# Rotary stage double-buffered and split across steps, its table load moved to the sync queue, and the forget-gate chain and cumulative sum rescheduled

A Trainium2 kernel in raw Bass, reviewed for correctness before it was run.

## The reference

~~~python
import math
import jax, jax.numpy as jnp
from jax import lax
import numpy as np
D_MODEL = 1024
BATCH = 1
SEQ = 512
DEPTH = 1
HEAD_DIM = 64
FOX_HEADS = 8
SWA_Q_HEADS = 8
SWA_KV_HEADS = 2
SWA_GROUP = SWA_Q_HEADS // SWA_KV_HEADS
WINDOW = 128
Q_BLOCK = 128
ROPE_THETA = 10000.0
D_FF = -(-8 * D_MODEL // (3 * 256)) * 256
DEEPNORM_ALPHA = (2 * DEPTH) ** 0.25
DEEPNORM_BETA = (8 * DEPTH) ** -0.25
LN_EPS = 1e-5
FOX_W = FOX_HEADS * HEAD_DIM
SWA_QW = SWA_Q_HEADS * HEAD_DIM
SWA_KVW = SWA_KV_HEADS * HEAD_DIM
IN_COLS = 3 * FOX_W + FOX_HEADS + SWA_QW + 2 * SWA_KVW + 2 * D_MODEL
kernel_name = "fox_swa_sink_gated_hybrid_deepnorm"
def layer_norm(x, g, b):
    xf = x.astype(jnp.float32)
    mu = jnp.mean(xf, axis=-1, keepdims=True)
    var = jnp.mean(jnp.square(xf - mu), axis=-1, keepdims=True)
    y = (xf - mu) * lax.rsqrt(var + LN_EPS)
    return (y * g.astype(jnp.float32) + b.astype(jnp.float32)).astype(x.dtype)
def apply_rope(x, pos):
    half = x.shape[-1] // 2
    inv_freq = ROPE_THETA ** (-jnp.arange(0, half, dtype=jnp.float32) / half)
    ang = pos[:, None] * inv_freq[None, :]
    cos = jnp.cos(ang)[None, :, None, :]
    sin = jnp.sin(ang)[None, :, None, :]
    xf = x.astype(jnp.float32)
    x1, x2 = xf[..., :half], xf[..., half:]
    out = jnp.concatenate([x1 * cos - x2 * sin, x2 * cos + x1 * sin], axis=-1)
    return out.astype(x.dtype)
def forgetting_attention(q, k, v, log_f):
    B, S, H, dh = q.shape
    nb = S // Q_BLOCK
    scale = 1.0 / math.sqrt(dh)
    c = jnp.cumsum(log_f, axis=1)
    cT = jnp.transpose(c, (0, 2, 1))
    qb = jnp.transpose(q.reshape(B, nb, Q_BLOCK, H, dh), (1, 0, 2, 3, 4))
    cb = jnp.transpose(c.reshape(B, nb, Q_BLOCK, H), (1, 0, 3, 2))
    kpos = jnp.arange(S)
    def one_block(args):
        qi, ci, i = args
        s = jnp.einsum('bqhd,bkhd->bhqk', qi, k, preferred_element_type=jnp.float32) * scale
        bias = ci[..., :, None] - cT[:, :, None, :]
        qpos = i * Q_BLOCK + jnp.arange(Q_BLOCK)
        mask = kpos[None, :] <= qpos[:, None]
        logits = jnp.where(mask[None, None], s + bias, -jnp.inf)
        p = jax.nn.softmax(logits, axis=-1)
        return jnp.einsum('bhqk,bkhd->bqhd', p.astype(v.dtype), v)
    out = lax.map(one_block, (qb, cb, jnp.arange(nb)))
    return jnp.transpose(out, (1, 0, 2, 3, 4)).reshape(B, S, H, dh)
def sliding_window_sink_attention(q, k, v, sinks):
    B, S, Hq, dh = q.shape
    W = WINDOW
    nb = S // W
    scale = 1.0 / math.sqrt(dh)
    qb = q.reshape(B, nb, W, SWA_KV_HEADS, SWA_GROUP, dh)
    def banded(t):
        tb = t.reshape(B, nb, W, SWA_KV_HEADS, dh)
        prev = jnp.concatenate([jnp.zeros_like(tb[:, :1]), tb[:, :-1]], axis=1)
        return jnp.concatenate([prev, tb], axis=2)
    kk, vv = banded(k), banded(v)
    s = jnp.einsum('bnqhgd,bnkhd->bnhgqk', qb, kk, preferred_element_type=jnp.float32) * scale
    i = jnp.arange(W)[:, None]
    j = jnp.arange(2 * W)[None, :]
    diff = W + i - j
    key_abs = jnp.arange(nb)[:, None, None] * W + j[None] - W
    mask = (diff >= 0)[None] & (diff < WINDOW)[None] & (key_abs >= 0)
    s = jnp.where(mask[None, :, None, None], s, -jnp.inf)
    sink = sinks.astype(jnp.float32).reshape(SWA_KV_HEADS, SWA_GROUP)[None, None, :, :, None, None]
    m = jnp.maximum(jnp.max(s, axis=-1, keepdims=True), sink)
    e = jnp.exp(s - m)
    denom = jnp.sum(e, axis=-1, keepdims=True) + jnp.exp(sink - m)
    p = e / denom
    out = jnp.einsum('bnhgqk,bnkhd->bnqhgd', p.astype(v.dtype), vv)
    return out.reshape(B, S, Hq, dh)
def hybrid_mixer(x, w_in, b_forget, attn_sinks, w_o_fox, w_o_swa, w_out):
    B, S, _ = x.shape
    proj = jnp.einsum('bsd,dc->bsc', x, w_in)
    sizes = [FOX_W, FOX_W, FOX_W, FOX_HEADS, SWA_QW, SWA_KVW, SWA_KVW, D_MODEL, D_MODEL]
    idx = list(np.cumsum(sizes)[:-1])
    q_f, k_f, v_f, f_logit, q_s, k_s, v_s, g_f, g_s = jnp.split(proj, idx, axis=-1)
    log_f = jax.nn.log_sigmoid((f_logit + b_forget).astype(jnp.float32))
    o_f = forgetting_attention(q_f.reshape(B, S, FOX_HEADS, HEAD_DIM),
                               k_f.reshape(B, S, FOX_HEADS, HEAD_DIM),
                               v_f.reshape(B, S, FOX_HEADS, HEAD_DIM), log_f)
    o_f = jnp.einsum('bsc,cd->bsd', o_f.reshape(B, S, FOX_W), w_o_fox)
    pos = jnp.arange(S, dtype=jnp.float32)
    qs = apply_rope(q_s.reshape(B, S, SWA_Q_HEADS, HEAD_DIM), pos)
    ks = apply_rope(k_s.reshape(B, S, SWA_KV_HEADS, HEAD_DIM), pos)
    o_s = sliding_window_sink_attention(qs, ks, v_s.reshape(B, S, SWA_KV_HEADS, HEAD_DIM), attn_sinks)
    o_s = jnp.einsum('bsc,cd->bsd', o_s.reshape(B, S, SWA_QW), w_o_swa)
    merged = jax.nn.sigmoid(g_f) * o_f + jax.nn.sigmoid(g_s) * o_s
    return jnp.einsum('bsd,de->bse', merged, w_out)
def swiglu_ffn(x, w_gate, w_up, w_down):
    h = jax.nn.silu(jnp.einsum('bsd,df->bsf', x, w_gate)) * jnp.einsum('bsd,df->bsf', x, w_up)
    return jnp.einsum('bsf,fd->bsd', h, w_down)
def setup_inputs(seed: int = 0) -> dict:
    key = jax.random.key(seed)
    ks = jax.random.split(key, 16)
    L = DEPTH
    nrm = jax.random.normal
    x = nrm(ks[0], (BATCH, SEQ, D_MODEL), jnp.float32)
    col_scale = jnp.concatenate([
        jnp.ones((2 * FOX_W,), jnp.float32),
        jnp.full((FOX_W,), DEEPNORM_BETA, jnp.float32),
        jnp.ones((FOX_HEADS + SWA_QW + SWA_KVW,), jnp.float32),
        jnp.full((SWA_KVW,), DEEPNORM_BETA, jnp.float32),
        jnp.ones((2 * D_MODEL,), jnp.float32)])
    w_in = nrm(ks[1], (L, D_MODEL, IN_COLS), jnp.float32) * (D_MODEL ** -0.5) * col_scale
    b_forget = 1.0 + 0.1 * nrm(ks[2], (L, FOX_HEADS), jnp.float32)
    attn_sinks = 0.5 * nrm(ks[3], (L, SWA_Q_HEADS), jnp.float32)
    w_o_fox = nrm(ks[4], (L, FOX_W, D_MODEL), jnp.float32) * (FOX_W ** -0.5)
    w_o_swa = nrm(ks[5], (L, SWA_QW, D_MODEL), jnp.float32) * (SWA_QW ** -0.5)
    w_out = nrm(ks[6], (L, D_MODEL, D_MODEL), jnp.float32) * (D_MODEL ** -0.5) * DEEPNORM_BETA
    ln1_g = 1.0 + 0.02 * nrm(ks[7], (L, D_MODEL), jnp.float32)
    ln1_b = 0.02 * nrm(ks[8], (L, D_MODEL), jnp.float32)
    w_gate = nrm(ks[9], (L, D_MODEL, D_FF), jnp.float32) * (D_MODEL ** -0.5)
    w_up = nrm(ks[10], (L, D_MODEL, D_FF), jnp.float32) * (D_MODEL ** -0.5)
    w_down = nrm(ks[11], (L, D_FF, D_MODEL), jnp.float32) * (D_FF ** -0.5) * DEEPNORM_BETA
    ln2_g = 1.0 + 0.02 * nrm(ks[12], (L, D_MODEL), jnp.float32)
    ln2_b = 0.02 * nrm(ks[13], (L, D_MODEL), jnp.float32)
    return {"x": x, "w_in": w_in, "b_forget": b_forget, "attn_sinks": attn_sinks,
            "w_o_fox": w_o_fox, "w_o_swa": w_o_swa, "w_out": w_out,
            "ln1_g": ln1_g, "ln1_b": ln1_b, "w_gate": w_gate, "w_up": w_up,
            "w_down": w_down, "ln2_g": ln2_g, "ln2_b": ln2_b}
def reference(x, w_in, b_forget, attn_sinks, w_o_fox, w_o_swa, w_out,
              ln1_g, ln1_b, w_gate, w_up, w_down, ln2_g, ln2_b):
    h = x
    for l in range(DEPTH):
        mix = hybrid_mixer(h, w_in[l], b_forget[l], attn_sinks[l], w_o_fox[l], w_o_swa[l], w_out[l])
        h = layer_norm(DEEPNORM_ALPHA * h + mix, ln1_g[l], ln1_b[l])
        ff = swiglu_ffn(h, w_gate[l], w_up[l], w_down[l])
        h = layer_norm(DEEPNORM_ALPHA * h + ff, ln2_g[l], ln2_b[l])
    return h
_drawn_inputs = setup_inputs
def setup_inputs(seed=0):
    import zlib
    import numpy as np
    out = dict(_drawn_inputs(seed))
    spreads = {}
    factors = {'b_forget': 64.0,
     'attn_sinks': 31.676,
     'ln1_g': 2.756,
     'ln1_b': 2.87,
     'ln2_g': 8.362,
     'ln2_b': 7.942}
    for name, (base, spread) in spreads.items():
        noise = np.random.default_rng([zlib.crc32(name.encode()), seed]).standard_normal(out[name].shape)
        drawn = base * np.exp(spread * noise) if base else spread * noise
        out[name] = __import__('jax').numpy.asarray(drawn.astype(out[name].dtype))
    for name, factor in factors.items():
        out[name] = (out[name] * factor).astype(out[name].dtype)
    return out
~~~

## The kernel before

This version passed the check below.

Parts that the change does not touch are left out, as marked.

~~~python
from contextlib import ExitStack
import numpy as np
import concourse.bass as bass
from concourse import mybir
ALU = mybir.AluOpType
ACT = mybir.ActivationFunctionType
F32 = mybir.dt.float32
F32R = mybir.dt.float32r
BF16 = mybir.dt.bfloat16
AX_X = mybir.AxisListType.X
P = 128
SEQ = 512
D = 1024
D_FF = 2816
HD = 64
HEADS = 8
FOX_W = HEADS * HD
KV_W = 2 * HD
ALPHA = 2.0 ** 0.25
LN_EPS = 1e-5
SCALE = 1.0 / HD ** 0.5
NEG = -1.0e30
TB = SEQ // P
KC = D // P
FT = D_FF // P
N_KS = 0
N_QS = (1, 2, 4, 5)
N_VF = 3
N_QF = 6
N_KF = 10
N_V = 14
N_G = 18
N_WO = 34
N_WOUT = 42
N_FF = 50
N_DN = N_FF + 2 * FT
SLABS = N_DN + FT
VF_W = KV_W + HEADS
FIRST = 4
RAW = 2
SPL = 4
AHEAD = SPL - 1
PART = (slice(0, D // 2), slice(D // 2, D))
LAST_LN = 2 * TB - 1
WOUT_TAIL = 4
DN_TAIL = 4
ROPE_SLABS = (N_KS, *N_QS)
ROPE_BANKS = (7, 0, 6, 5, 1)
POOL_LO = (N_FF, N_FF + 1, N_FF + 2)
UNITS = 16
V_BANKS = (2, 3, 4, 7)
WOUT_BANKS = ((6, 7), (0, 1), (2, 3), (4, 5))
DN_BANKS = ((2, 3), (4, 5), (6, 7), (0, 1))
FF_BANKS = ((6, 7), (0, 1))
O_BANK = 1
def unit_step(a):
    return 6 + a if a < 8 else 19 + a - 8
def units_at(n, stage):
    return [a for a in range(UNITS) if unit_step(a) + stage == n]
def proj_bank(n):
    if n in ROPE_SLABS:
        return ROPE_BANKS[ROPE_SLABS.index(n)]
    if n < N_V:
        return 0 if n % 2 else 7
# ... lines 65 to 75 left out
def probT_parts_before(a):
    return sum(len(pt_parts(b)) for b in range(a))
def half(g):
    return slice(g * HD, (g + 1) * HD)
def unit_place(a):
    u = a % 8
    return u // 2, u % 2
def program(nc, xT, x, slabs, vf_slab, rope, sel, b_forget, sinks, ln1_g, ln1_b, ln2_g, ln2_b, out):
    ctx = ExitStack()
    with ctx:
# ... lines 86 to 88 left out
        def sem(name):
            return ctx.enter_context(nc.semaphore(name))
        xh = at("xh", 0, [P, KC, SEQ], F32R)
        xl = at("xl", 16, [P, KC, SEQ], F32R)
        mh = at("mh", 0, [P, KC, SEQ], F32R)
        ml = at("ml", 16, [P, KC, SEQ], F32R)
        ah = at("ah", 0, [P, SPL, SEQ], F32R)
        al = at("al", 8, [P, SPL, SEQ], F32R)
        sg = at("sg", 16, [P, 2, SEQ])
        ln2p = at("ln2p", 20, [P, 2, D])
        x_raw = at("x_raw", 32, [P, KC, SEQ])
        q_s = at("q_s", 32, [P, HEADS, SEQ], F32R)
        kh_s = at("kh_s", 48, [P, 2, SEQ], F32R)
        kl_s = at("kl_s", 52, [P, SEQ], F32R)
        v_s = at("v_s", 54, [P, TB, 2, 2 * HD], F32R)
        rope1 = at("rope1", 58, [P, SEQ])
        rope2 = at("rope2", 60, [P, SEQ])
        rope3 = at("rope3", 62, [P, SEQ])
        gates = at("gates", 32, [P, KC, 2, SEQ])
        hTh = at("hTh", 32, [P, KC, SEQ], F32R)
        hTl = at("hTl", 48, [P, KC, SEQ], F32R)
        kh_f = at("kh_f", 64, [P, HEADS, SEQ], F32R)
        kl_f = at("kl_f", 80, [P, 4, SEQ], F32R)
        q_f = at("q_f", 88, [P, HEADS, SEQ], F32R)
        v_f = at("v_f", 104, [P, TB, HEADS, 2 * HD], F32R)
        o_f = at("o_f", 88, [P, 4, 2, SEQ], F32R)
        o_s = at("o_s", 120, [P, 4, 2, SEQ], F32R)
        res = at("res", 64, [P, TB, D])
# ... lines 117 to 142 left out
        sink_sb = at("sink_sb", 204.875, [P, HEADS])
        fg = at("fg", 205, [P, 10, TB * HEADS])
        c_hi = at("c_hi", 206.25, [P, TB * HEADS], F32R)
        nmax = at("nmax", 206.375, [P, 2, 4])
# ... lines 147 to 150 left out
        stats = at("stats", 206.6875, [P, 2, 12])
        mv = at("mv", 206.8125, [P, 2, 2])
        rstd = at("rstd", 206.84375, [P, 2, 4])
        eps_sb = at("eps_sb", 206.90625, [P, 1])
        warm = at("warm", 206.9375, [P, 1])
        ps = ctx.enter_context(nc.psum_tensor("ps", [P, 8, 512], F32))
        x_landed = [sem(f"x_landed{c}") for c in range(KC)]
        part_landed = [sem(f"part_landed{k}") for k in range(4)]
        part_hi = sem("part_hi")
        part_lo = sem("part_lo")
        first_landed = {n: sem(f"first_landed{n}") for n in range(2, FIRST)}
        slab_landed = [sem(f"slab_landed{r}") for r in range(RAW)]
        small_landed = sem("small_landed")
        res_landed = sem("res_landed")
        ln2_landed = sem("ln2_landed")
        consts_made = sem("consts_made")
        x_hi = sem("x_hi")
        x_lo = sem("x_lo")
        hi_ready = sem("hi_ready")
        lo_ready = sem("lo_ready")
        slab_done = sem("slab_done")
        rope_rot = sem("rope_rot")
        rope_cos = sem("rope_cos")
        rope_sin = sem("rope_sin")
        rope_sum = sem("rope_sum")
        rope_hi = sem("rope_hi")
        rope_done = sem("rope_done")
        vs_taken = sem("vs_taken")
        qk_hi = sem("qk_hi")
# ... lines 180 to 182 left out
        gate_taken = sem("gate_taken")
        fg_dve = sem("fg_dve")
        fg_act = sem("fg_act")
        cum_done = sem("cum_done")
# ... lines 187 to 238 left out
        def width_of(n):
            return KC * VF_W if n == N_VF else D
        block = ctx.enter_context(nc.Block())
        @block.sync
        def _(sp):
            def load(n):
                if n < FIRST:
                    src = vf_slab if n == N_VF else slabs[n]
                    sp.dma_start(first_raw[:, n, 0:width_of(n)], src).then_inc(first_landed[n], 16)
                else:
                    sp.dma_start(raw[:, (n % RAW) * D:(n % RAW + 1) * D], slabs[n - 1])\
                        .then_inc(slab_landed[n % RAW], 16)
            for c in range(KC):
                sp.dma_start(x_raw[:, c, :], xT[c]).then_inc(x_landed[c], 16)
                if c < 2:
                    sp.dma_start(first_raw[:, 0, PART[c]], slabs[0][:, PART[c]]).then_inc(part_landed[c], 16)
            for q in range(2):
                sp.dma_start(first_raw[:, 1, PART[q]], slabs[1][:, PART[q]]).then_inc(part_landed[2 + q], 16)
            for n in range(2, FIRST + RAW):
                load(n)
            with sp.Fori(0, (SLABS - FIRST - RAW) // RAW) as i:
                for r in range(RAW):
                    n = FIRST + RAW + r
                    sp.wait_ge(lo_ready, i * RAW + (n - RAW + 1))
                    sp.dma_start(raw[:, (n % RAW) * D:(n % RAW + 1) * D],
                                 slabs[bass.ds(i * RAW + (n - 1), 1)].rearrange("a p n -> (a p) n"))\
                        .then_inc(slab_landed[n % RAW], 16)
            for t in range(TB):
                for half in range(2):
                    sp.wait_ge((ln_left, ln_right)[half], TB + t + 1)
                    cols = slice(512 * half, 512 * half + 512)
                    sp.dma_start(out[t * P:(t + 1) * P, cols], res[:, t, cols]).then_inc(out_landed, 16)
            sp.wait_ge(out_landed, 16 * 2 * TB)
        @block.gpsimd
        def _(pool):
            pool.memset(ident[:, :], 0.0).then_inc(consts_made, 1)
            pool.memset(ones[:, :], 1.0).then_inc(consts_made, 1)
            pool.memset(mask_b[:, :], 0.0).then_inc(consts_made, 1)
            pool.memset(stack[:, :, :], 1.0).then_inc(consts_made, 1)
            pool.wait_ge(consts_made, 4)
            pool.affine_select(out=ident[:, :], in_=ident[:, :], compare_op=ALU.not_equal, fill=1.0,
                               base=0, pattern=[[-1, P]], channel_multiplier=1).then_inc(consts_made, 1)
            pool.affine_select(out=tri[:, :], in_=ones[:, :], compare_op=ALU.is_ge, fill=0.0,
                               base=0, pattern=[[1, P]], channel_multiplier=-1).then_inc(consts_made, 1)
            pool.affine_select(out=mask_b[:, 0:P], in_=mask_b[:, 0:P], compare_op=ALU.is_gt, fill=NEG,
                               base=0, pattern=[[1, P]], channel_multiplier=-1).then_inc(consts_made, 1)
            pool.affine_select(out=mask_b[:, P:2 * P], in_=mask_b[:, P:2 * P], compare_op=ALU.is_ge, fill=NEG,
                               base=0, pattern=[[-1, P]], channel_multiplier=1).then_inc(consts_made, 1)
            pool.wait_ge(consts_made, 8)
            pool.tensor_copy(ident_b[:, :], ident[:, :]).then_inc(consts_made, 1)
            pool.memset(eps_sb[:, :], LN_EPS).then_inc(consts_made, 1)
            pool.wait_ge(x_landed[KC - 1], 16)
            pool.dma_start(cs[:, :, :], rope).then_inc(small_landed, 16)
            pool.dma_start(sel_sb[:, :], sel).then_inc(small_landed, 16)
            pool.dma_start(bf_sb[:, :], b_forget.partition_broadcast(P)).then_inc(small_landed, 16)
            pool.dma_start(sink_sb[:, :], sinks.partition_broadcast(P)).then_inc(small_landed, 16)
            for k in range(len(ROPE_SLABS)):
                pool.wait_ge(rope_rot, k + 1)
                if k == 0:
                    pool.wait_ge(small_landed, 64)
                pool.tensor_tensor(rope3[:, :], rope2[:, :], cs[:, 1, :], ALU.mult).then_inc(rope_sin, 1)
            pool.wait_ge(pv_done, UNITS)
            pool.dma_start(res[:, :, :], x.rearrange("(t p) d -> p t d", p=P)).then_inc(res_landed, 16)
            pool.dma_start(ln1p[:, 0, :], ln1_g.partition_broadcast(P)).then_inc(res_landed, 16)
            pool.dma_start(ln1p[:, 1, :], ln1_b.partition_broadcast(P)).then_inc(res_landed, 16)
            def slab_lo(n):
                pool.wait_ge(hi_ready, n + 1)
                pool.wait_ge(lo_ready, n)
                pool.tensor_tensor(slot(sl, n), raw_of(n), slot(sh, n).bitcast(F32), ALU.subtract)\
                    .then_inc(lo_ready, 1)
            def reciprocal_root(k):
                v, _, r, y = (rstd[:, k % 2, q:q + 1] for q in range(4))
                pool.wait_ge(ln_var, k + 1)
                if k >= 2:
                    pool.wait_ge(ln_left, k - 1)
                pool.tensor_scalar(v, mv[:, k % 2, 1:2], LN_EPS, -0.5, ALU.add, ALU.mult).then_inc(ln_newton, 1)
                pool.wait_ge(ln_rec, k + 1)
                pool.wait_ge(ln_newton, 2 * k + 1)
                pool.tensor_scalar(y, r, v, r, ALU.mult, ALU.mult).then_inc(ln_newton, 1)
                pool.wait_ge(ln_newton, 2 * k + 2)
                pool.tensor_scalar(y, y, 1.5, r, ALU.add, ALU.mult).then_inc(ln_rstd, 1)
            def right_half(k):
                r = res[:, k % TB, D // 2:D]
                b = (ln1p, ln2p)[k // TB][:, 1, D // 2:D]
                pool.wait_ge(ln_scaled, k + 1)
                pool.tensor_tensor(r, r, b, ALU.add).then_inc(ln_right, 1)
            for k in range(TB):
                reciprocal_root(k)
# ... lines 327 to 342 left out
        def _(act):
            def slab_hi(n):
                if n < FIRST:
                    act.wait_ge(first_landed[n], 16)
                else:
                    act.wait_ge(slab_landed[n % RAW], landed_count(n))
                    act.wait_ge(slab_done, n - SPL + 1)
                act.activation(slot(sh, n, width_of(n)), raw_of(n), ACT.Copy).then_inc(hi_ready, 1)
            def rope_rotate(n, k):
                b = proj_bank(n)
                act.wait_ge(slab_done, n + 1)
                act.wait_ge(rope_cos, k + 1)
                if k:
                    act.wait_ge(rope_sin, k)
                else:
                    act.wait_ge(x_lo, KC)
                for q in range(4):
                    last = act.activation(rope2[32 * (q ^ 1):32 * (q ^ 1) + 32, :], ps[32 * q:32 * q + 32, b, :],
                                          ACT.Copy, scale=1.0 if n == N_KS else SCALE)
                last.then_inc(rope_rot, 1)
            def rope_split(n, k):
                act.wait_ge(rope_sum, k + 1)
                if n == N_KS:
                    for g in range(2):
                        for dst in range(2):
                            last = act.activation(kh_s[half(dst), g, :], rope1[half(g), :], ACT.Copy)
                else:
                    j = N_QS.index(n)
                    for g in range(2):
                        last = act.activation(q_s[half(g), 2 * j + g, :], rope1[half(g), :], ACT.Copy)
                last.then_inc(rope_hi, 1)
            def take(n):
                b = proj_bank(n)
                if n == N_VF:
                    act.wait_ge(slab_done, n + 1)
                    act.wait_ge(fg_dve, 1)
                    for a in range(2):
                        last = act.activation(
                            v_s[:, 2 * a:2 * a + 2, :, 0:HD],
                            ps[:, 2 + a, 0:2 * VF_W].rearrange("p (b c) -> p b c", b=2)[:, :, 0:KV_W]
                            .rearrange("p b (g d) -> p b g d", g=2), ACT.Copy)
                    last.then_inc(v_hi, 1)
                elif N_QF <= n < N_KF:
                    act.wait_ge(slab_done, n + 1)
                    for g in range(2):
                        last = act.activation(q_f[half(g), 2 * (n - N_QF) + g, :], ps[half(g), b, :], ACT.Copy,
                                              scale=SCALE)
                    last.then_inc(qk_hi, 1)
                elif N_KF <= n < N_V:
# ... lines 392 to 396 left out
                elif n == N_G - 1:
                    act.wait_ge(slab_done, n + 1)
                    for t in range(TB):
                        act.activation(v_f[:, t, :, 0:HD], ps[:, V_BANKS[t], :].rearrange("p (h d) -> p h d", d=HD),
                                       ACT.Copy).then_inc(v_hi, 1)
                elif N_G <= n < N_WO:
                    act.wait_ge(slab_done, n + 1)
                    m, w = (n - N_G) // 2, (n - N_G) % 2
                    act.activation(gates[:, m, w, :], ps[:, b, :], ACT.Copy).then_inc(gate_taken, 1)
            def exps(a):
                b = a % 2
# ... lines 408 to 420 left out
            def take_probT(a):
# ... lines 422 to 424 left out
                for k, (bank, w) in enumerate(pt_parts(a)):
                    act.activation(pth[:, 512 * k:512 * k + w], ps[:, bank, 0:w], ACT.Copy).then_inc(probT_hi, 1)
            def take_o_low(a):
                j, g = unit_place(a)
                act.wait_ge(pv_done, a + 1)
                if a >= 1:
                    act.wait_ge(o_sum_done, a)
                act.activation(o_low[half(g), :], ps[half(1), O_BANK, :], ACT.Copy).then_inc(o_low_done, 1)
            def take_o(a):
                j, g = unit_place(a)
# ... lines 435 to 437 left out
            def rstd_root(k):
                act.wait_ge(ln_var, k + 1)
                if k == 0:
                    act.wait_ge(consts_made, 10)
                act.activation(rstd[:, k % 2, 1:2], mv[:, k % 2, 1:2], ACT.Sqrt, bias=eps_sb[:, :]).then_inc(ln_root, 1)
            def scale_right(k):
                r = res[:, k % TB, D // 2:D]
                act.wait_ge(ln_centred, k + 1)
                act.wait_ge(ln_rstd, k + 1)
                act.activation(r, r, ACT.Copy, scale=rstd[:, k % 2, 3:4]).then_inc(ln_scaled, 1)
            def h_hi(t):
                act.wait_ge(hT_done, t + 1)
                for half in range(2):
                    src = ps[:, WOUT_BANKS[t][half], :].rearrange("p (c q) -> p c q", c=4)
                    act.activation(hTh[:, 4 * half:4 * half + 4, t * P:(t + 1) * P], src, ACT.Copy)\
                        .then_inc(hT_hi, 1)
            def part_of_slab_hi(n, q):
                act.wait_ge(part_landed[2 * n + q], 16)
                act.activation(slot(sh, n)[:, PART[q]], raw_of(n)[:, PART[q]], ACT.Copy)\
                    .then_inc(hi_ready if q else part_hi, 1)
            for c in range(KC):
                act.wait_ge(x_landed[c], 16)
                act.activation(xh[:, c, :], x_raw[:, c, :], ACT.Copy).then_inc(x_hi, 1)
                if c < 2:
                    part_of_slab_hi(0, c)
            for q in range(2):
                part_of_slab_hi(1, q)
            for n in range(2, AHEAD + 1):
                slab_hi(n)
            for n in range(1, N_WOUT + KC - WOUT_TAIL + 1):
                if n - 1 in ROPE_SLABS and n < N_QF:
                    rope_rotate(n - 1, ROPE_SLABS.index(n - 1))
                take(n - 1)
                if n == N_VF + 2:
                    act.wait_ge(fg_dve, 3)
                    act.activation(fg[:, 2, :], fg[:, 1, :], ACT.Exp, scale=-1.0).then_inc(fg_act, 1)
                    act.wait_ge(fg_dve, 4)
                    act.activation(fg[:, 4, :], fg[:, 3, :], ACT.Ln).then_inc(fg_act, 1)
                if n == N_QF - 1:
                    act.activation(warm[:, :], eps_sb[:, :], ACT.Exp)
                for a in units_at(n, 2):
                    take_o_low(a)
                for a in units_at(n, 1):
                    take_probT(a)
                for a in units_at(n, 0):
                    exps(a)
                if n == N_QF:
                    rope_rotate(n - 1, len(ROPE_SLABS) - 1)
                for a in units_at(n, 2):
                    take_o(a)
                if N_WO <= n < N_WOUT:
                    m = n - N_WO
                    act.wait_ge(gate_taken, 2 * m + 2)
                    act.activation(gates[:, m, :, :], gates[:, m, :, :], ACT.Sigmoid).then_inc(gate_sig, 1)
                slab_hi(n + AHEAD)
                if n - 1 in ROPE_SLABS:
                    rope_split(n - 1, ROPE_SLABS.index(n - 1))
                if N_WO < n <= N_WOUT:
                    m = n - 1 - N_WO
                    act.wait_ge(merge_sum, m + 1)
                    act.activation(mh[:, m, :], mg[:, m % 2, :], ACT.Copy).then_inc(merge_hi, 1)
            for k in range(2):
                rstd_root(k)
                scale_right(k)
            h_hi(0)
            rstd_root(2)
            slab_hi(N_FF)
            scale_right(2)
# ... lines 506 to 520 left out
            for k in range(2):
                act.wait_ge(ff_done, k + 1)
                act.activation(ah[:, k, :], ffT[:, k, :], ACT.Copy).then_inc(a_hi, 1)
            with act.Fori(1, FT // 2) as i:
                for r in range(4):
# ... lines 526 to 532 left out
                    act.wait_ge(slab_done, i * 4 + (m - SPL + 1))
                    act.activation(slot(sh, m), raw_of(m), ACT.Copy).then_inc(hi_ready, 1)
            def down_step(i, r, slab, split):
                m = N_DN + r + AHEAD + 1
# ... lines 537 to 542 left out
                if slab:
                    act.wait_ge(slab_landed[m % RAW], i * (16 * 4 // RAW) + landed_count(m))
                    act.wait_ge(slab_done, i * 4 + (m - SPL + 1))
                    act.activation(slot(sh, m), raw_of(m), ACT.Copy).then_inc(hi_ready, 1)
            with act.Fori(0, 4) as i:
                for r in range(4):
# ... lines 549 to 555 left out
        @block.vector
        def _(dve):
            def slab_lo(n):
                dve.wait_ge(hi_ready, n + 1)
                w = width_of(n)
                dve.tensor_tensor(slot(sl, n, w), raw_of(n), slot(sh, n, w).bitcast(F32),
                                  ALU.subtract).then_inc(lo_ready, 1)
            def low(dst, src, hi):
                return dve.tensor_tensor(dst, src, hi.bitcast(F32), ALU.subtract)
            def rope_cosine(n, k):
                dve.wait_ge(slab_done, n + 1)
                if k == 0:
                    dve.wait_ge(small_landed, 64)
                else:
                    dve.wait_ge(rope_done, k)
                dve.scalar_tensor_tensor(out=rope1[:, :], in0=ps[:, proj_bank(n), :],
                                         scalar=1.0 if n == N_KS else SCALE, in1=cs[:, 0, :],
                                         op0=ALU.mult, op1=ALU.mult).then_inc(rope_cos, 1)
            def rope_finish(n, k):
                dve.wait_ge(rope_sin, k + 1)
                dve.wait_ge(rope_cos, k + 1)
                dve.tensor_tensor(rope1[:, :], rope1[:, :], rope3[:, :], ALU.add).then_inc(rope_sum, 1)
                dve.wait_ge(rope_sum, k + 1)
                dve.wait_ge(rope_hi, k + 1)
                for g in range(2):
                    if n == N_KS:
                        last = low(kl_s[half(g), :], rope1[half(g), :], kh_s[half(g), g, :])
                    else:
                        h = 2 * N_QS.index(n) + g
                        last = low(q_s[half(1 - g), h, :], rope1[half(g), :], q_s[half(g), h, :])
                last.then_inc(rope_done, 1)
            def take(n):
                b = proj_bank(n)
                if n == N_VF:
                    dve.wait_ge(v_hi, 1)
                    for a in range(2):
                        last = low(v_s[:, 2 * a:2 * a + 2, :, HD:2 * HD],
                                   ps[:, 2 + a, 0:2 * VF_W].rearrange("p (b c) -> p b c", b=2)[:, :, 0:KV_W]
                                   .rearrange("p b (g d) -> p b g d", g=2),
                                   v_s[:, 2 * a:2 * a + 2, :, 0:HD])
                    last.then_inc(vs_taken, 1)
                elif N_QF <= n < N_KF:
                    dve.wait_ge(qk_hi, n - N_QF + 1)
                    for g in range(2):
                        h = 2 * (n - N_QF) + g
                        last = dve.scalar_tensor_tensor(
                            out=q_f[half(1 - g), h, :], in0=ps[half(g), b, :], scalar=SCALE,
                            in1=q_f[half(g), h, :].bitcast(F32), op0=ALU.mult, op1=ALU.subtract)
                    last.then_inc(qk_taken, 1)
                elif N_KF <= n < N_V:
                    dve.wait_ge(qk_hi, n - N_QF + 1)
                    for g in range(2):
                        last = low(kl_f[half(g), n - N_KF, :], ps[half(g), b, :], kh_f[half(g), 2 * (n - N_KF) + g, :])
                    last.then_inc(qk_taken, 1)
                elif n == N_G - 1:
                    for t in range(TB):
                        dve.wait_ge(v_hi, t + 2)
                        low(v_f[:, t, :, HD:2 * HD], ps[:, V_BANKS[t], :].rearrange("p (h d) -> p h d", d=HD),
                            v_f[:, t, :, 0:HD]).then_inc(v_taken, 1)
            fgn = [0]
            def fg_step(ins):
                fgn[0] += 1
                ins.then_inc(fg_dve, 1)
                dve.wait_ge(fg_dve, fgn[0])
            def forget_gate_1():
                z, az, e, u, lnu = (fg[:, k, :] for k in range(5))
                dve.wait_ge(slab_done, N_VF + 1)
                logit = ps[:, 2:4, 0:2 * VF_W].rearrange("p a (b c) -> p a b c", b=2)[:, :, :, KV_W:VF_W]
                bf = bf_sb[:, :].unsqueeze(1).unsqueeze(1).broadcast_to([P, 2, 2, HEADS])
                fg_step(dve.tensor_tensor(z.rearrange("p (a b h) -> p a b h", a=2, b=2), logit, bf, ALU.add))
                fg_step(dve.tensor_scalar(az, z, -1.0, None, ALU.mult))
                fg_step(dve.tensor_tensor(az, z, az, ALU.max))
            def forget_gate_2():
                z, az, e, u, lnu, um, d, ru, mn, lf = (fg[:, k, :] for k in range(10))
                dve.wait_ge(fg_act, 1)
                fg_step(dve.tensor_scalar(u, e, 1.0, None, ALU.add))
                fg_step(dve.tensor_scalar(um, u, -1.0, None, ALU.add))
                fg_step(dve.tensor_tensor(d, e, um, ALU.subtract))
                fg_step(dve.reciprocal(ru, u))
                fg_step(dve.tensor_tensor(d, d, ru, ALU.mult))
                fg_step(dve.tensor_scalar(mn, z, 0.0, None, ALU.min))
                fg_step(dve.tensor_tensor(mn, mn, d, ALU.subtract))
                dve.wait_ge(fg_act, 2)
                fg_step(dve.tensor_tensor(lf, mn, lnu, ALU.subtract))
            def bias_stacks():
                dve.wait_ge(cum_done, 1)
                c_sb, c_lo = fg[:, 0, :], fg[:, 1, :]
                fg_step(dve.tensor_copy(c_sb, ps[:, 4, 0:TB * HEADS]))
                fg_step(dve.tensor_copy(c_hi[:, :], c_sb))
                fg_step(dve.tensor_tensor(c_lo, c_sb, c_hi[:, :].bitcast(F32), ALU.subtract))
                dve.wait_ge(consts_made, 4)
                th = lambda ap: ap.rearrange("p (t h) -> p t h", t=TB)
                fg_step(dve.tensor_scalar(stack[:, :, 0:8], th(c_hi[:, :].bitcast(F32)), -1.0, None, ALU.mult))
# ... lines 649 to 679 left out
            def normalise(a):
                b = a % 2
                dve.wait_ge(exp_done, a + 1)
                if a < 8:
                    dve.tensor_tensor(den[:, b, :], den[:, b, :], esink[:, b, :], ALU.add).then_inc(den_part, 1)
                    dve.wait_ge(den_part, a + 1)
                dve.reciprocal(rden[:, b, :], den[:, b, :]).then_inc(rden_done, 1)
# ... lines 687 to 703 left out
            def take_o(a):
# ... lines 705 to 707 left out
                dve.wait_ge(o_sum_done, a + 1)
                low(dst[half(g), j, 1, :], o_sum[half(g), :], dst[half(g), j, 0, :]).then_inc(o_lo, 1)
            def merge(m):
                b = 2 + 2 * (m % 2)
# ... lines 712 to 719 left out
                if m >= 2:
                    dve.wait_ge(merge_hi, m - 1)
                dve.tensor_tensor(mg[:, m % 2, :], mt1[:, :], mt2[:, :], ALU.add).then_inc(merge_sum, 1)
            def merge_low(m):
                dve.wait_ge(merge_hi, m + 1)
# ... lines 725 to 731 left out
            def layer_norm(k):
# ... lines 733 to 777 left out
                for q in range(2 if k == LAST_LN else 1):
# ... lines 779 to 781 left out
                    dve.scalar_tensor_tensor(out=r, in0=r, scalar=rstd[:, s, 3:4], in1=params[:, 1, cols[q]],
                                             op0=ALU.mult, op1=ALU.add).then_inc(ln_right if q else ln_left, 1)
            def h_lo(t):
                tok = slice(t * P, (t + 1) * P)
                for q in range(2):
                    dve.wait_ge(hT_hi, 2 * t + q + 1)
                    src = ps[:, WOUT_BANKS[t][q], :].rearrange("p (c q) -> p c q", c=4)
                    last = low(hTl[:, 4 * q:4 * q + 4, tok], src, hTh[:, 4 * q:4 * q + 4, tok])
                last.then_inc(hT_ready, 1)
            def part_of_slab_lo(n, q):
                dve.wait_ge(hi_ready if q else part_hi, n + 1)
                low(slot(sl, n)[:, PART[q]], raw_of(n)[:, PART[q]], slot(sh, n)[:, PART[q]])\
                    .then_inc(lo_ready if q else part_lo, 1)
            for c in range(KC):
                dve.wait_ge(x_hi, c + 1)
                dve.tensor_tensor(xl[:, c, :], x_raw[:, c, :], xh[:, c, :].bitcast(F32), ALU.subtract)\
                    .then_inc(x_lo, 1)
                if c < 2:
                    part_of_slab_lo(0, c)
            for q in range(2):
                part_of_slab_lo(1, q)
            for n in range(2, AHEAD + 1):
                slab_lo(n)
            for n in range(1, N_WOUT + KC - WOUT_TAIL + 1):
                if n - 1 in ROPE_SLABS and n < N_QF:
                    rope_cosine(n - 1, ROPE_SLABS.index(n - 1))
                if n == N_VF + 1:
                    forget_gate_1()
                if n == N_VF + 2:
                    forget_gate_2()
                take(n - 1)
                for a in units_at(n, 2):
                    sum_o(a)
                for a in units_at(n, 0):
                    maxima(a)
                if n == N_QF:
                    rope_cosine(n - 1, len(ROPE_SLABS) - 1)
                for a in units_at(n, 1):
                    take_probT(a)
                if n == N_QF:
                    bias_stacks()
                if n == N_QF + 1:
                    take_stacks()
                for a in units_at(n + 1, 0):
                    if a >= 8:
                        head_bias(a - 8)
                for a in units_at(n, 0):
                    normalise(a)
                for a in units_at(n, 2):
                    take_o(a)
                if N_WO < n <= N_WOUT:
                    merge(n - 1 - N_WO)
                slab_lo(n + AHEAD)
                if n - 1 in ROPE_SLABS:
                    rope_finish(n - 1, ROPE_SLABS.index(n - 1))
                if N_WO < n <= N_WOUT:
                    merge_low(n - 1 - N_WO)
            for t in range(3):
                layer_norm(t)
            for t in range(3):
                h_lo(t)
            layer_norm(3)
            dve.wait_ge(lo_ready, N_FF + 3)
            slab_lo(N_FF + 3)
            h_lo(3)
            def hidden(f):
                dve.wait_ge(silu_done, f + 1)
# ... lines 849 to 854 left out
            for k in range(2):
                dve.wait_ge(a_hi, k + 1)
                low(al[:, k, :], ffT[:, k, :], ah[:, k, :]).then_inc(a_lo, 1)
            with dve.Fori(1, FT // 2) as i:
                for r in range(4):
# ... lines 860 to 867 left out
                    dve.wait_ge(hi_ready, i * 4 + (m + 1))
                    low(slot(sl, m), raw_of(m), slot(sh, m)).then_inc(lo_ready, 1)
            def down_step(i, r, slab, split):
                m = N_DN + r + AHEAD + 1
# ... lines 872 to 876 left out
                if slab:
                    dve.wait_ge(hi_ready, i * 4 + (m + 1))
                    low(slot(sl, m), raw_of(m), slot(sh, m)).then_inc(lo_ready, 1)
            with dve.Fori(0, 4) as i:
                for r in range(4):
# ... lines 882 to 887 left out
        def _(pe):
            def mm3(dst, lh, ll, rh, rl, start, stop):
                pe.matmul(dst, lh, rh, start=start, stop=False)
                pe.matmul(dst, ll, rh, start=False, stop=False)
# ... lines 892 to 895 left out
            def scores(a):
# ... lines 897 to 901 left out
                if a == 0:
                    pe.wait_ge(vs_taken, 1)
                    pe.wait_ge(consts_made, 9)
                elif a == 8:
                    pe.wait_ge(v_taken, TB)
# ... lines 907 to 909 left out
                if a < 8:
                    pe.wait_ge(rope_done, 2 + j)
                else:
                    pe.wait_ge(bias_l_ready, u + 1)
# ... lines 914 to 958 left out
            def cumulative():
                pe.wait_ge(fg_dve, 11)
                pe.wait_ge(consts_made, 9)
                lf = fg[:, 9, :]
                for t in range(TB):
# ... lines 964 to 968 left out
            def stacks():
                pe.wait_ge(fg_dve, 18)
                for t in range(TB):
                    last = pe.transpose(ps[0:64, 4, t * P:(t + 1) * P], stack[:, t, :], ident[:, :])
# ... lines 973 to 1036 left out
            def rows(n, c, lhs, bank, q, t, start, stop):
                return mm3(ps[:, bank, :], *lhs(c, t), *cut(n, 512 * q, 512 * q + 512), start=start, stop=stop)
            def merged(c, t):
                return mh[:, c, t * P:(t + 1) * P], ml[:, c, t * P:(t + 1) * P]
            def turn(n):
                for a in units_at(n, 1):
                    transposes(a)
            for n in range(N_WOUT):
                for a in units_at(n, 0):
                    scores(a)
                for a in units_at(n, 2):
                    values(a)
                if n == N_QF:
                    cumulative()
                if n == N_QF + 1:
                    stacks()
                slab(n, lambda: turn(n))
            def by_blocks(n0, first, count, lhs, banks, slab_wait, hook, signal_slabs):
                end = first + count - 1
                for t in range(TB):
                    slabwise = t == 0 or (signal_slabs and t == TB - 1)
                    order = [(c, q) for c in range(first, end + 1) for q in range(2)]
                    if not slabwise:
                        order.sort(key=lambda cq: (cq[1], cq[0]))
                    for c, q in order:
                        if t == 0 and q == 0:
                            slab_wait(c)
# ... lines 1064 to 1171 left out
def kernel(**inputs):
# ... lines 1173 to 1191 left out
    args = [nc.dram_tensor(f"in_{k}", v.shape, mybir.dt.from_np(v.dtype), kind="ExternalInput").ap()
            for k, v in arrays.items()]
    out = nc.dram_tensor("out_0", (SEQ, D), F32, kind="ExternalOutput").ap()
# ... lines 1195 to 1198 left out
~~~

## The change

The change shortens the opening steps, where the rotary work on the SWA slabs holds up the vector and scalar engines. `rope1` becomes two buffers, so that the cosine product of one slab no longer waits for the low part of the previous one. `rope_finish` is split into `rope_add`, before the slab split, and `rope_low`, one step later. The rotary table gets its own early load and semaphore, the forget-gate arithmetic moves to the end of step 4, and the cumulative sum with its stacks moves from steps 6 and 7 to steps 10 and 11.

~~~diff
--- before.py
+++ after.py
@@ -41,8 +41,9 @@
 SPL = 4
 AHEAD = SPL - 1
 PART = (slice(0, D // 2), slice(D // 2, D))
 LAST_LN = 2 * TB - 1
+N_CUM = 10
 WOUT_TAIL = 4
 DN_TAIL = 4
 ROPE_SLABS = (N_KS, *N_QS)
 ROPE_BANKS = (7, 0, 6, 5, 1)
@@ -100,9 +101,9 @@
         q_s = at("q_s", 32, [P, HEADS, SEQ], F32R)
         kh_s = at("kh_s", 48, [P, 2, SEQ], F32R)
         kl_s = at("kl_s", 52, [P, SEQ], F32R)
         v_s = at("v_s", 54, [P, TB, 2, 2 * HD], F32R)
-        rope1 = at("rope1", 58, [P, SEQ])
+        rope1 = [at("rope1_even", 58, [P, SEQ]), at("rope1_odd", 146, [P, SEQ])]
         rope2 = at("rope2", 60, [P, SEQ])
         rope3 = at("rope3", 62, [P, SEQ])
         gates = at("gates", 32, [P, KC, 2, SEQ])
         hTh = at("hTh", 32, [P, KC, SEQ], F32R)
@@ -159,8 +160,9 @@
         part_hi = sem("part_hi")
         part_lo = sem("part_lo")
         first_landed = {n: sem(f"first_landed{n}") for n in range(2, FIRST)}
         slab_landed = [sem(f"slab_landed{r}") for r in range(RAW)]
+        cs_landed = sem("cs_landed")
         small_landed = sem("small_landed")
         res_landed = sem("res_landed")
         ln2_landed = sem("ln2_landed")
         consts_made = sem("consts_made")
@@ -253,8 +255,9 @@
                 if c < 2:
                     sp.dma_start(first_raw[:, 0, PART[c]], slabs[0][:, PART[c]]).then_inc(part_landed[c], 16)
             for q in range(2):
                 sp.dma_start(first_raw[:, 1, PART[q]], slabs[1][:, PART[q]]).then_inc(part_landed[2 + q], 16)
+            sp.dma_start(cs[:, :, :], rope).then_inc(cs_landed, 16)
             for n in range(2, FIRST + RAW):
                 load(n)
             with sp.Fori(0, (SLABS - FIRST - RAW) // RAW) as i:
                 for r in range(RAW):
@@ -287,16 +290,17 @@
             pool.wait_ge(consts_made, 8)
             pool.tensor_copy(ident_b[:, :], ident[:, :]).then_inc(consts_made, 1)
             pool.memset(eps_sb[:, :], LN_EPS).then_inc(consts_made, 1)
             pool.wait_ge(x_landed[KC - 1], 16)
-            pool.dma_start(cs[:, :, :], rope).then_inc(small_landed, 16)
             pool.dma_start(sel_sb[:, :], sel).then_inc(small_landed, 16)
             pool.dma_start(bf_sb[:, :], b_forget.partition_broadcast(P)).then_inc(small_landed, 16)
             pool.dma_start(sink_sb[:, :], sinks.partition_broadcast(P)).then_inc(small_landed, 16)
             for k in range(len(ROPE_SLABS)):
                 pool.wait_ge(rope_rot, k + 1)
                 if k == 0:
-                    pool.wait_ge(small_landed, 64)
+                    pool.wait_ge(cs_landed, 16)
+                else:
+                    pool.wait_ge(rope_sum, k)
                 pool.tensor_tensor(rope3[:, :], rope2[:, :], cs[:, 1, :], ALU.mult).then_inc(rope_sin, 1)
             pool.wait_ge(pv_done, UNITS)
             pool.dma_start(res[:, :, :], x.rearrange("(t p) d -> p t d", p=P)).then_inc(res_landed, 16)
             pool.dma_start(ln1p[:, 0, :], ln1_g.partition_broadcast(P)).then_inc(res_landed, 16)
@@ -364,13 +368,13 @@
                 act.wait_ge(rope_sum, k + 1)
                 if n == N_KS:
                     for g in range(2):
                         for dst in range(2):
-                            last = act.activation(kh_s[half(dst), g, :], rope1[half(g), :], ACT.Copy)
+                            last = act.activation(kh_s[half(dst), g, :], rope1[k % 2][half(g), :], ACT.Copy)
                 else:
                     j = N_QS.index(n)
                     for g in range(2):
-                        last = act.activation(q_s[half(g), 2 * j + g, :], rope1[half(g), :], ACT.Copy)
+                        last = act.activation(q_s[half(g), 2 * j + g, :], rope1[k % 2][half(g), :], ACT.Copy)
                 last.then_inc(rope_hi, 1)
             def take(n):
                 b = proj_bank(n)
                 if n == N_VF:
@@ -467,15 +471,8 @@
             for n in range(1, N_WOUT + KC - WOUT_TAIL + 1):
                 if n - 1 in ROPE_SLABS and n < N_QF:
                     rope_rotate(n - 1, ROPE_SLABS.index(n - 1))
                 take(n - 1)
-                if n == N_VF + 2:
-                    act.wait_ge(fg_dve, 3)
-                    act.activation(fg[:, 2, :], fg[:, 1, :], ACT.Exp, scale=-1.0).then_inc(fg_act, 1)
-                    act.wait_ge(fg_dve, 4)
-                    act.activation(fg[:, 4, :], fg[:, 3, :], ACT.Ln).then_inc(fg_act, 1)
-                if n == N_QF - 1:
-                    act.activation(warm[:, :], eps_sb[:, :], ACT.Exp)
                 for a in units_at(n, 2):
                     take_o_low(a)
                 for a in units_at(n, 1):
                     take_probT(a)
@@ -489,8 +486,15 @@
                     m = n - N_WO
                     act.wait_ge(gate_taken, 2 * m + 2)
                     act.activation(gates[:, m, :, :], gates[:, m, :, :], ACT.Sigmoid).then_inc(gate_sig, 1)
                 slab_hi(n + AHEAD)
+                if n == N_VF + 1:
+                    act.wait_ge(fg_dve, 3)
+                    act.activation(fg[:, 2, :], fg[:, 1, :], ACT.Exp, scale=-1.0).then_inc(fg_act, 1)
+                    act.wait_ge(fg_dve, 4)
+                    act.activation(fg[:, 4, :], fg[:, 3, :], ACT.Ln).then_inc(fg_act, 1)
+                    act.wait_ge(consts_made, 10)
+                    act.activation(warm[:, :], eps_sb[:, :], ACT.Exp)
                 if n - 1 in ROPE_SLABS:
                     rope_split(n - 1, ROPE_SLABS.index(n - 1))
                 if N_WO < n <= N_WOUT:
                     m = n - 1 - N_WO
@@ -564,26 +568,27 @@
                 return dve.tensor_tensor(dst, src, hi.bitcast(F32), ALU.subtract)
             def rope_cosine(n, k):
                 dve.wait_ge(slab_done, n + 1)
                 if k == 0:
-                    dve.wait_ge(small_landed, 64)
-                else:
-                    dve.wait_ge(rope_done, k)
-                dve.scalar_tensor_tensor(out=rope1[:, :], in0=ps[:, proj_bank(n), :],
+                    dve.wait_ge(cs_landed, 16)
+                if k >= 2:
+                    dve.wait_ge(rope_done, k - 1)
+                dve.scalar_tensor_tensor(out=rope1[k % 2][:, :], in0=ps[:, proj_bank(n), :],
                                          scalar=1.0 if n == N_KS else SCALE, in1=cs[:, 0, :],
                                          op0=ALU.mult, op1=ALU.mult).then_inc(rope_cos, 1)
-            def rope_finish(n, k):
+            def rope_add(k):
                 dve.wait_ge(rope_sin, k + 1)
                 dve.wait_ge(rope_cos, k + 1)
-                dve.tensor_tensor(rope1[:, :], rope1[:, :], rope3[:, :], ALU.add).then_inc(rope_sum, 1)
+                dve.tensor_tensor(rope1[k % 2][:, :], rope1[k % 2][:, :], rope3[:, :], ALU.add).then_inc(rope_sum, 1)
+            def rope_low(n, k):
                 dve.wait_ge(rope_sum, k + 1)
                 dve.wait_ge(rope_hi, k + 1)
                 for g in range(2):
                     if n == N_KS:
-                        last = low(kl_s[half(g), :], rope1[half(g), :], kh_s[half(g), g, :])
+                        last = low(kl_s[half(g), :], rope1[k % 2][half(g), :], kh_s[half(g), g, :])
                     else:
                         h = 2 * N_QS.index(n) + g
-                        last = low(q_s[half(1 - g), h, :], rope1[half(g), :], q_s[half(g), h, :])
+                        last = low(q_s[half(1 - g), h, :], rope1[k % 2][half(g), :], q_s[half(g), h, :])
                 last.then_inc(rope_done, 1)
             def take(n):
                 b = proj_bank(n)
                 if n == N_VF:
@@ -619,8 +624,9 @@
                 dve.wait_ge(fg_dve, fgn[0])
             def forget_gate_1():
                 z, az, e, u, lnu = (fg[:, k, :] for k in range(5))
                 dve.wait_ge(slab_done, N_VF + 1)
+                dve.wait_ge(small_landed, 48)
                 logit = ps[:, 2:4, 0:2 * VF_W].rearrange("p a (b c) -> p a b c", b=2)[:, :, :, KV_W:VF_W]
                 bf = bf_sb[:, :].unsqueeze(1).unsqueeze(1).broadcast_to([P, 2, 2, HEADS])
                 fg_step(dve.tensor_tensor(z.rearrange("p (a b h) -> p a b h", a=2, b=2), logit, bf, ALU.add))
                 fg_step(dve.tensor_scalar(az, z, -1.0, None, ALU.mult))
@@ -804,12 +810,12 @@
                 slab_lo(n)
             for n in range(1, N_WOUT + KC - WOUT_TAIL + 1):
                 if n - 1 in ROPE_SLABS and n < N_QF:
                     rope_cosine(n - 1, ROPE_SLABS.index(n - 1))
+                if n - 2 in ROPE_SLABS:
+                    rope_low(n - 2, ROPE_SLABS.index(n - 2))
                 if n == N_VF + 1:
                     forget_gate_1()
-                if n == N_VF + 2:
-                    forget_gate_2()
                 take(n - 1)
                 for a in units_at(n, 2):
                     sum_o(a)
                 for a in units_at(n, 0):
@@ -817,11 +823,11 @@
                 if n == N_QF:
                     rope_cosine(n - 1, len(ROPE_SLABS) - 1)
                 for a in units_at(n, 1):
                     take_probT(a)
-                if n == N_QF:
+                if n == N_CUM:
                     bias_stacks()
-                if n == N_QF + 1:
+                if n == N_CUM + 1:
                     take_stacks()
                 for a in units_at(n + 1, 0):
                     if a >= 8:
                         head_bias(a - 8)
@@ -830,11 +836,13 @@
                 for a in units_at(n, 2):
                     take_o(a)
                 if N_WO < n <= N_WOUT:
                     merge(n - 1 - N_WO)
+                if n - 1 in ROPE_SLABS:
+                    rope_add(ROPE_SLABS.index(n - 1))
                 slab_lo(n + AHEAD)
-                if n - 1 in ROPE_SLABS:
-                    rope_finish(n - 1, ROPE_SLABS.index(n - 1))
+                if n == N_VF + 1:
+                    forget_gate_2()
                 if N_WO < n <= N_WOUT:
                     merge_low(n - 1 - N_WO)
             for t in range(3):
                 layer_norm(t)
@@ -1045,11 +1053,11 @@
                 for a in units_at(n, 0):
                     scores(a)
                 for a in units_at(n, 2):
                     values(a)
-                if n == N_QF:
+                if n == N_CUM:
                     cumulative()
-                if n == N_QF + 1:
+                if n == N_CUM + 1:
                     stacks()
                 slab(n, lambda: turn(n))
             def by_blocks(n0, first, count, lhs, banks, slab_wait, hook, signal_slabs):
                 end = first + count - 1
~~~

## The check

The check is the build for the chip, then a run in the instruction-level simulator with its race detector on. The run must end, and the outputs must be finite and agree with the reference within bounds. The ways it can end:

A. it passes
B. a data race: two accesses to the same memory (SBUF, PSUM or DRAM) that nothing orders, a PSUM bank conflict among them
C. a semaphore race: a wait that different increments can meet, or an increment or clear that is not ordered with a wait and can change what the wait sees
D. deadlock or hang: instructions wait on each other for ever, whether the build finds the cycle, the simulator stops, or the run times out
E. NaN or inf turns up in an output or on the way
F. wrong values: finite, but they differ from the reference by more than the check allows
G. a read of memory that was never written or still holds another tile's data, or an access out of bounds
H. the build refuses the kernel: no space, an operand or instruction that the hardware rules do not allow, or a check of the builder such as low-precision accumulation
I. the chip stops the program with an error

## The review, before the run

**Rotary buffers.** Slabs 0, 1, 2, 4, 5 are k = 0..4.
- `rope1[k % 2]` is rewritten by `rope_cosine(k)`. For k >= 2 this waits `rope_done >= k - 1`, so `rope_low(k-2)` is complete. That call itself waited `rope_hi >= k - 1`, so the scalar engine's read in `rope_split` is also over.
- The vector program must reach `rope_low(k-2)` before `rope_cosine(k)`. `rope_low` for k = 0, 1, 2 is at steps 2, 3, 4. `rope_cosine` for k = 2, 3, 4 is at steps 3, 5, 6. There is no self-wait.
- Same-engine reads after writes are guarded: `rope_add` waits `rope_cos`, and `rope_low` waits `rope_sum`.
- `rope3` was protected only through the old `rope_done` chain. The new `pool.wait_ge(rope_sum, k)` replaces it: k adds means rope3 of k-1 has been read.
- `rope2` keeps `act.wait_ge(rope_sin, k)`.

**Consumers of `rope_done`.** `scores(a)` wants `2 + j`.
- Counts 2, 3, 4, 5 arrive at vector steps 3, 4, 6, 7.
- They are needed at PE steps 6, 8, 10, 12. None depends on a later PE step.

**Address 146 KiB for `rope1_odd`.** This deserves the least trust, because the map there is not shown.
- The first write is at vector step 2. That is after `slab_lo(3)`, which waited `hi_ready` 4, and after `rope_add(0)` waited `rope_cos` 1, so an overlap with `first_raw` would be harmless.
- The last read is `rope_low` for slab 4 at the top of vector step 6, before `maxima(0)`. Attention buffers filled by `exps(0)` or `take_probT(0)` come after that through the maxima.
- Only an overlap with something live in steps 2 to 6 (a constant, `cs`, `raw`, the split slots) would hurt.

**Small loads.**
- `cs` has one DMA and one semaphore. Both readers, pool k = 0 and vector k = 0, wait `cs_landed` 16.
- `small_landed` now totals 48, and `forget_gate_1` waits 48 at step 4.
- `sink_sb` and `sel_sb` serve the attention work from step 6 on. The scalar engine waits `fg_dve` 3 and PE waits `fg_dve` 11, so both inherit the order.
- A remaining wait for 64 in unseen code would hang; none is visible.

**Forget gate.**
- The scalar order at step 4 is `take(3)`, `slab_hi(7)`, wait `fg_dve` 3, Exp, wait `fg_dve` 4, Ln.
- The vector order is `forget_gate_1`, `take(3)`, `slab_lo(7)`, `forget_gate_2`. `slab_lo(7)` needs `hi_ready` 8, already issued before Exp, so no cycle forms.
- The step counts stay 3 + 8 = 11, matching PE's wait.
- `consts_made` reaches exactly 10 (4 + 4 + 2), enough for the `warm` read of `eps_sb`.

**PSUM bank 4 at steps 10 and 11.**
- Projections use banks 7 and 0 there, and values use bank 1.
- Scores at the old steps were units 0 and 1; now they are 4 and 5, with the same parity. The old code already shared those steps with bank 4.
- Transposes are now units 3 and 4. Unit 0 ran beside the stacks in the old version. Unit 7 runs in step 14, when `V_BANKS` holds bank 4. So neither parity appears to use that bank.
- `stacks` waits `fg_dve` 18, which follows the copy of the sum out of bank 4.
- `take_stacks` precedes `normalise(5)`, on which the step 12 transposes depend. Slab 14's write to bank 4 is therefore ordered.
- `fg[:, 9]` has its own space until step 10. `head_bias` first runs at step 18, well after step 11.

**Deadlock at steps 10 and 11.** Vector `take_probT(3)` precedes `bias_stacks` and needs slab 10's turn. PE issues `cumulative` before that turn and waits there for finished forget-gate steps and for `consts_made` 9. Nothing loops back.

**Rope banks.** DVE and ACT reads of one bank are still separated by `rope_cos`. Later PE writes follow through `rope_done`, the normalise chain or waits on `rope_rot`.

**Numerics.** The operations are the same, in the same order within each slab.

Chances: A 79, B 6, C 2, D 5, E 1, F 4, G 1, H 1, I 1.

Forecast: A.

## The result

The version passed the check.

## An earlier try

An earlier version of this change failed with a data race:

~~~text
RaceCondition: Single-core race (core 0)
READ(bf_sb_101) without proper synchronization with prior op WRITE(bf_sb_101) that updates small_landed to 32, but this READ only waited on small_landed >= 0. The prior op is SDMA packets on SWDGE queue 0 (qPoolDynamic) engines 0,1,2,3,4,5,6,7,8,9,10,11,12,13,14,15 (#1 on engine 0).
Prior Instruction I-199 :  PL DMACopy out=[dt.float32@bf_sb_101_set:[[8, 128], [1, 8]]] in=[dt.float32@in_b_forget_set:[[0, 128], [1, 8]]] queue=qPoolDynamic mode=Copy oob_is_err=True cce_op=AluOpType.bypass single_packet=False ant_dge_precooked=False  update:S[small_landed]+=16
Current Instruction I-1204 : DVE TensorTensor wait:S[slab_done]>=4 out=[dt.float32@fg_103_set:[[320, 128], [1, 32]]] in=[dt.float32@ps_set+1152:[[4096, 128], [512, 2], [136, 2], [1, 8]], dt.float32@bf_sb_101_set:[[8, 128], [0, 2], [0, 2], [1, 8]]] op=AluOpType.add  update:S[fg_dve]++1
~~~

From that version to this one:

~~~diff
--- before.py
+++ after.py
@@ -619,18 +619,19 @@
                             v_f[:, t, :, 0:HD]).then_inc(v_taken, 1)
             fgn = [0]
             def fg_step(ins):
                 fgn[0] += 1
                 ins.then_inc(fg_dve, 1)
                 dve.wait_ge(fg_dve, fgn[0])
             def forget_gate_1():
                 z, az, e, u, lnu = (fg[:, k, :] for k in range(5))
                 dve.wait_ge(slab_done, N_VF + 1)
+                dve.wait_ge(small_landed, 48)
                 logit = ps[:, 2:4, 0:2 * VF_W].rearrange("p a (b c) -> p a b c", b=2)[:, :, :, KV_W:VF_W]
                 bf = bf_sb[:, :].unsqueeze(1).unsqueeze(1).broadcast_to([P, 2, 2, HEADS])
                 fg_step(dve.tensor_tensor(z.rearrange("p (a b h) -> p a b h", a=2, b=2), logit, bf, ALU.add))
                 fg_step(dve.tensor_scalar(az, z, -1.0, None, ALU.mult))
                 fg_step(dve.tensor_tensor(az, z, az, ALU.max))
             def forget_gate_2():
                 z, az, e, u, lnu, um, d, ru, mn, lf = (fg[:, k, :] for k in range(10))
                 dve.wait_ge(fg_act, 1)
                 fg_step(dve.tensor_scalar(u, e, 1.0, None, ALU.add))
~~~

## Why

**The small loads are the place the evidence decides.** Before the change, `rope_cosine` at k = 0 ran `dve.wait_ge(small_landed, 64)`. That one line covered `cs`, `sel_sb`, `bf_sb` and `sink_sb` for everything later on the vector engine.

The change gives `cs` its own semaphore, so the line becomes `dve.wait_ge(cs_landed, 16)`. The cover for the other three tables goes with it.

The earlier try shows the result. Its race is a vector `TensorTensor` reading `bf_sb` that "only waited on small_landed >= 0". Its single listed wait, `S[slab_done]>=4`, is `dve.wait_ge(slab_done, N_VF + 1)` in `forget_gate_1`. The only edit from that version to the passing one is `dve.wait_ge(small_landed, 48)` at that spot.

The number 48 is right because three DMAs of 16 now share the semaphore. The `bf_sb` write is the one that takes the count to 32, but 32 would not identify it. The Trainium skill page "DMA: Bandwidth & Descriptors" says an intermediate count does not tell which bytes have landed when several DMAs share a semaphore. A wait left at 64 could never be met, since only 48 can arrive. Neither slip was run.

**`sink_sb` and `sel_sb`.** The wait precedes the first `fg_step`. Any engine that later waits for `fg_dve` inherits it: the scalar engine at 3 in step 4, PE at 11 in `cumulative`. The readers themselves are left out above.

**`rope3`.** Formerly `rope_cosine(k)` waited `rope_done >= k`. By way of `rope_cos` and `rope_rot`, that held Pool's next write until add k-1 had finished. With two `rope1` buffers the wait is only `rope_done >= k - 1`, which vouches for add k-2.

`pool.wait_ge(rope_sum, k)` states that order directly at Pool. The scalar engine also gives it: `rope_split` of k-1 waits for `rope_sum` k earlier in its program than the `rope_rotate` of k that raises `rope_rot` to k + 1, for which Pool waits. A version without the new wait was not run.

**`rope1`.** `rope_cosine(k)` rewrites the buffer of k-2 after `dve.wait_ge(rope_done, k - 1)`. `rope_low(k-2)` signals that count after its own `rope_hi` wait, so both the vector and the scalar reads are over. For k = 2, 3, 4 the cosine is at vector steps 3, 5, 6 and the needed `rope_low` at 2, 3, 4. Hence the wait is always on earlier code.

**Forget gate order in step 4.** On the scalar engine `slab_hi(7)` comes first, then the Ln wait for `fg_dve` 4. On the vector engine `slab_lo(7)`, which waits `hi_ready` 8, comes first, then `forget_gate_2`, which makes `fg_dve` 4.

The order agrees on both sides. Had the scalar block stayed above `slab_hi` in step 4, Ln's wait would stand before the split that gives `hi_ready` 8. On the vector side, the wait for `hi_ready` 8 would stand before the step that gives `fg_dve` 4. Scalar would wait for vector and vector for scalar. Not run.

**Cumulative sum.** PE, `bias_stacks` and `take_stacks` all move through `N_CUM`, so the counts of 11 and 18 keep their meaning. `fg_step` still runs in the same order. In step 10 PE issues `cumulative` before the slab turn that `take_probT(3)` needs, so no cycle forms.

**Not settled by the code shown.** The neighbours of `rope1_odd` at 146 KiB, the address of `cs` beside buffers live when sync now loads it, and the banks of scores and transposes are left out. The pass shows no fault there in the simulator. No run isolates any of them.

## On a chip

No run on a chip is shown, so timing, and the accuracy of the moved Exp and Ln against a chip's activation tables, stay open. The Trainium skill page "VectorE: DVE Perf Modes" reports stale same-engine reads on trn2 when no semaphore separates the two instructions; the rotary and forget-gate steps in the printed code do carry such waits.

## The review in hindsight

The forecast was right. The deciding step is "`small_landed` now totals 48, and `forget_gate_1` waits 48 at step 4." That is the line whose absence made the earlier try fail.

The step is stated as a count check, however. The review does not say that the deleted `small_landed` 64 wait in `rope_cosine` had been the vector engine's cover for `bf_sb`, nor that the new line replaces it. Comparing the removed wait with every later vector reader of the four tables would have put this first among the risks.

The `rope3` paragraph did make that kind of argument. It names the old `rope_done` chain as the protection and the new `rope_sum` wait as its replacement. Its word "only" is too strong, since the scalar engine's `rope_sum` wait in `rope_split`, ahead of the next `rope_rotate`, gives the same order in both versions. The step 4 ordering of `slab_hi(7)`, `slab_lo(7)` and the gate was also worked out correctly.

The review gave least trust to the 146 KiB address, which the listing cannot settle. Its remark on bank 4 ("neither parity appears to use that bank") is an inference from which units ran beside it before, and is worded as such.

## What to carry to other kernels

When a shared DMA semaphore is split, or a wait on it narrowed, list every buffer the old wait covered and every later reader, on that engine and on engines that took their order from it. With no drain or barrier in between, as here, each one needs a wait of its own or an inherited one. Where the DMAs on it are in flight together, recompute the new total and wait for all of it, since a partial count of a semaphore they share does not say which transfer landed.
